# A change to a kernel

A Trainium2 kernel in raw Bass. Each change is traced through the code before it is run; then its result is given, and at the end why.

## The inputs

From the reference program:

~~~python
D_MODEL = 1024
BATCH = 1
SEQ = 512
DEPTH = 1
GRID_W = 64
CTX_LEN = 256
N_HEADS = 8
QK_NOPE_DIM = 64
QK_ROPE_DIM = 32
V_HEAD_DIM = 64
Q_LORA_RANK = 384
KV_LORA_RANK = 256
ROPE_THETA = 10000.0
CONV_DIM = 512
CONV_WIDTH = 3
D_FF = 2816
Q_BLOCK = 128
EPS = 1e-6
ATTN_DIM = N_HEADS * V_HEAD_DIM
KV_END = KV_LORA_RANK
KR_END = KV_END + QK_ROPE_DIM
Q_END = KR_END + Q_LORA_RANK
CX_END = Q_END + CONV_DIM
CB_END = CX_END + CONV_DIM
CC_END = CB_END + CONV_DIM
GA_END = CC_END + D_MODEL
GC_END = GA_END + D_MODEL
IN_COLS = GC_END
kernel_name = 'hybrid_mla_shortconv_convffn_dit_block'
_drawn_inputs = setup_inputs
def setup_inputs(seed: int = 0) -> dict:
    key = jax.random.key(seed)
    ks = jax.random.split(key, 24)
    L, D = DEPTH, D_MODEL
    def nrm(k, shape, fan_in, gain=1.0):
        return jax.random.normal(k, shape, jnp.float32) * (gain * fan_in ** -0.5)
    def norm_gain(k, shape):
        return 1.0 + 0.05 * jax.random.normal(k, shape, jnp.float32)
    def bias(k, shape):
        return 0.02 * jax.random.normal(k, shape, jnp.float32)
    return {
        'x': jax.random.normal(ks[0], (BATCH, SEQ, D), jnp.float32),
        'c': jax.random.normal(ks[1], (BATCH, D), jnp.float32),
        'ctx': jax.random.normal(ks[2], (BATCH, CTX_LEN, D), jnp.float32),
        'c_ctx': jax.random.normal(ks[3], (D,), jnp.float32),
        'w_ada': nrm(ks[4], (L, D, 6 * D), D, 0.5),
        'b_ada': bias(ks[5], (L, 6 * D)),
        'norm1_g': norm_gain(ks[6], (L, D)),
        'w_in': nrm(ks[7], (L, D, IN_COLS), D),
        'q_norm_g': norm_gain(ks[8], (L, Q_LORA_RANK)),
        'kv_norm_g': norm_gain(ks[9], (L, KV_LORA_RANK)),
        'w_uq': nrm(ks[10], (L, Q_LORA_RANK, N_HEADS * (QK_NOPE_DIM + QK_ROPE_DIM)), Q_LORA_RANK),
        'w_ukv': nrm(ks[11], (L, KV_LORA_RANK, N_HEADS * (QK_NOPE_DIM + V_HEAD_DIM)), KV_LORA_RANK),
        'conv_w': nrm(ks[12], (L, CONV_WIDTH, CONV_DIM), CONV_WIDTH),
        'conv_b': bias(ks[13], (L, CONV_DIM)),
        'w_attn_out': nrm(ks[14], (L, ATTN_DIM, D), ATTN_DIM),
        'w_conv_out': nrm(ks[15], (L, CONV_DIM, D), CONV_DIM),
        'w_o': nrm(ks[16], (L, D, D), D),
        'norm2_g': norm_gain(ks[17], (L, D)),
        'w_up': nrm(ks[18], (L, D, 2 * D_FF), D),
        'ffn_conv_w': nrm(ks[19], (L, CONV_WIDTH, 2 * D_FF), CONV_WIDTH),
        'ffn_conv_b': bias(ks[20], (L, 2 * D_FF)),
        'w_down': nrm(ks[21], (L, D_FF, D), D_FF),
        'final_g': norm_gain(ks[22], (D,)),
    }
def setup_inputs(seed=0):
    import zlib
    import numpy as np
    out = dict(_drawn_inputs(seed))
    spreads = {}
    factors = {'ctx': 8.0,
     'c_ctx': 4.159,
     'norm1_g': 3.045,
     'q_norm_g': 8.0,
     'kv_norm_g': 8.0,
     'w_uq': 4.16,
     'conv_b': 26.147,
     'norm2_g': 3.579,
     'ffn_conv_b': 8.0}
    for name, (base, spread) in spreads.items():
        noise = np.random.default_rng([zlib.crc32(name.encode()), seed]).standard_normal(out[name].shape)
        drawn = base * np.exp(spread * noise) if base else spread * noise
        out[name] = __import__('jax').numpy.asarray(drawn.astype(out[name].dtype))
    for name, factor in factors.items():
        out[name] = (out[name] * factor).astype(out[name].dtype)
    return out
~~~

## The kernel

This version passes the check below. Parts that the changes do not touch are left out, as marked.

~~~python
from contextlib import ExitStack
import numpy as np
import concourse.bass as bass
from concourse import mybir
F32 = mybir.dt.float32
F32R = mybir.dt.float32r
ACT = mybir.ActivationFunctionType
ALU = mybir.AluOpType
AX = mybir.AxisListType
P = 128
D = 1024
T = 512
C = 256
K = T + C
GRID_W = 64
HEADS = 8
NOPE, ROPE, VDIM = 64, 32, 64
QK = NOPE + ROPE
QR, KVR = 384, 256
CONV = 512
FF = 2816
# ... lines 22 to 30 left out
DT = D // P
QT, KVT, CT, FT = QR // P, KVR // P, CONV // P, FF // P
TT, CTT, KT = T // P, C // P, K // P
SCALE = float(QK) ** -0.5
SLOTS = 4
UNIT = 1024
BANK = 512
R_C, R_CC, R_BADA, R_N1, R_N2, R_FG = 0, 8, 16, 64, 72, 80
R_QG = 88
R_KVG = R_QG + QT
R_CB = R_KVG + KVT
R_CW = R_CB + CT
R_END0 = R_CW + 3 * CT
R_FW = P
R_FB = R_FW + 6 * FT
R_END = R_FB + 2 * FT
U_ADA = 0
U_Q = U_ADA + 2 * DT
U_KV = U_Q + QT
U_KR = U_KV + KVT
U_UQ = U_KR + 1
U_V = U_UQ + HEADS // 2
U_N = U_V + 1
U_CONV = U_N + 1
# ... lines 55 to 60 left out
def build(nc, x, c, ctx, c_ctx, w_ada, b_ada, norm1_g, w_in, q_norm_g, kv_norm_g, w_uq, w_ukv, conv_w,
# ... lines 62 to 64 left out
    with stack:
        def sem(name):
            return stack.enter_context(nc.semaphore(name))
        def sb(name, shape, dt=F32, scope=stack):
            return scope.enter_context(nc.sbuf_tensor(name, shape, dt))
# ... lines 70 to 74 left out
        work = sb("work", [P, 6, T])
        tab = sb("tab", [P, T])
        ident = sb("ident", [P, P])
        ones = sb("ones", [P, P])
        eps = sb("eps", [P, 1])
        prm = sb("prm", [P, R_END])
# ... lines 81 to 83 left out
        cvec = sb("cvec", [P, DT, 2])
        small = sb("small", [P, 32])
        early = ExitStack()
        xt = sb("xt", [P, KT, D], scope=early)
# ... lines 88 to 90 left out
        chi = sb("chi", [P, DT, C], F32R, scope=early)
        clo = sb("clo", [P, DT, C], F32R, scope=early)
        xnT = sb("xnT", [P, DT, K], scope=early)
        ht = sb("ht", [P, 2, K], scope=early)
        early.close()
        att = ExitStack()
        qhi = sb("qhi", [P, HEADS, T], F32R, scope=att)
        qlo = sb("qlo", [P, HEADS, T], F32R, scope=att)
# ... lines 99 to 105 stand in the diff
        ptlo = sb("ptlo", [P, KT, T], F32R, scope=att)
        ckhi = sb("ckhi", [P, KVT, K], F32R, scope=att)
        cklo = sb("cklo", [P, KVT, K], F32R, scope=att)
        khi = sb("khi", [P, 2, K], F32R, scope=att)
        klo = sb("klo", [P, 2, K], F32R, scope=att)
        vs = sb("vs", [P, KT, HEADS, 2 * VDIM], F32R, scope=att)
        pr = ExitStack()
        ckraw = sb("ckraw", [P, KVT, K], scope=pr)
# ... lines 114 to 142 left out
        ps = stack.enter_context(nc.psum_tensor("ps", [P, 8, BANK], F32))
        def wide(bank):
            return ps[:, bank:bank + 2, :].rearrange("p b n -> p (b n)")[:, 0:K]
        raw_loaded = [sem(f"raw_loaded{s}") for s in range(SLOTS)]
        w_hi, w_lo, w_used = sem("w_hi"), sem("w_lo"), sem("w_used")
        S = {}
        def s(name):
            if name not in S:
                S[name] = sem(name)
            return S[name]
        def wait(e, semaphore, value):
            if not (isinstance(value, int) and value <= 0):
                e.wait_ge(semaphore, value)
# ... lines 156 to 170 left out
        def column_tile(slot, w, c0, kt=DT):
# ... lines 172 to 183 left out
        def plain(t, slot, n=UNIT):
# ... lines 185 to 199 left out
        def split_hi(act, u, slot):
            arrived(act, u, slot)
            wait(act, w_used, u - SLOTS + 1)
            rv, hv, _ = views(u, slot)
            for n, (r, h) in enumerate(zip(rv, hv)):
                ins = nc.scalar.activation(h, r, ACT.Copy)
            ins.then_inc(w_hi, 1)
        def split_lo(e, u, slot, engine=None):
            e.wait_ge(w_hi, u + 1)
            rv, hv, lv = views(u, slot)
            for r, h, l in zip(rv, hv, lv):
                ins = (engine or nc.gpsimd).tensor_tensor(out=l, in0=r, in1=h.bitcast(F32), op=ALU.subtract)
            ins.then_inc(w_lo, 1)
# ... lines 213 to 219 left out
        def keys_ready(e, pair, part):
            if (pair, part) == (HEADS // 2 - 1, 1):
                used(e, U_N)
            else:
                e.wait_ge(s("k_ps"), 2 * pair + part + 1)
        flat = work[:].rearrange("p a n -> p (a n)")
        sqk = [flat[:, m * K:(m + 1) * K] for m in range(2)]
        def qval(h):
            return (work[:, 3, :], qtmp[:])[h % 2]
        def probs(g):
            if g % 3 < 2:
                return prob[:, g % 3, :]
            return flat[:, 2 * T:2 * T + K]
        kraw = flat[:, 2 * T + K:2 * T + 2 * K]
        def neg_max(g):
            return small[:, 14 + g % 4:15 + g % 4]
# ... lines 236 to 243 stand in the diff
            pe.matmul(o, l[0], r[0], start=start, stop=False)
            pe.matmul(o, l[0], r[1], start=False, stop=False)
            return pe.matmul(o, l[1], r[0], start=False, stop=stop)
        def project(pe, o, slot, hi, lo, kt=DT, k0=0, start=True, stop=True):
            for k in range(kt):
                last = mm3(pe, o, (tile_of(whi, slot, k0 + k), tile_of(wlo, slot, k0 + k)),
                           (hi[:, k, :], lo[:, k, :]), start and k == 0, stop and k == kt - 1)
            return last
        def x3_add(dve, d):
            dve.wait_ge(s("x3_sq"), d + 1)
            if d == 0:
                nc.vector.tensor_copy(work[:, 2, :], work[:, 0, :]).then_inc(s("x3_ssq"), 1)
            else:
                dve.wait_ge(s("x3_ssq"), d)
                nc.vector.tensor_tensor(out=work[:, 2, :], in0=work[:, 2, :], in1=work[:, d % 2, :], op=ALU.add).then_inc(s("x3_ssq"), 1)
# ... lines 259 to 268 stand in the diff
            for m in range(KVT):
                u = U_KV + m
                load(sp, u, u % SLOTS, column_tile(u % SLOTS, w_in, m * P))
            kr = raw[:, U_KR % SLOTS, 0:DT * QK].rearrange("p (k n) -> p k n", n=QK)
            load(sp, U_KR, U_KR % SLOTS, [(kr[:, k:k + 4, :], rows_of(w_in, k, k + 4, KR_END - QK, QK)) for k in (0, 4)])
            for m in range(4):
                slot = (U_UQ + m) % SLOTS
                view = raw[:, slot, 0:2 * QT * QK].rearrange("p (k h n) -> p k h n", k=QT, n=QK)
                load(sp, U_UQ + m, slot, [(view[:, :, h, :], rows_of(w_uq, 0, QT, (2 * m + h) * QK, QK)) for h in (0, 1)])
# ... lines 278 to 284 left out
            def load_ada2(n, k, g):
# ... lines 286 to 288 left out
                rows = w_ada[k * P:(k + 1) * P, :] if isinstance(k, int) else w_ada[bass.ds(k * P, P), :]
# ... lines 290 to 327 left out
            for n in range(2):
                sp.wait_ge(s("y_act"), TT * (n + 1))
                sp.wait_ge(s("y_dve"), 3 * (n + 1))
                sp.dma_start(out_v[:, :, n * 512:(n + 1) * 512], yo[:, :, n * 512:(n + 1) * 512]).then_inc(s("stored"), 16)
            sp.wait_ge(s("stored"), 32)
        @block.gpsimd
        def _(pool):
            nc.gpsimd.memset(ident[:], 0.0).then_inc(s("consts"), 1)
            nc.gpsimd.memset(ones[:], 1.0).then_inc(s("consts"), 1)
            nc.gpsimd.memset(eps[:], EPS).then_inc(s("consts"), 1)
            pool.wait_ge(s("consts"), 3)
# ... lines 339 to 356 stand in the diff
                src = kraw[h % 2 * NOPE:(h % 2 + 1) * NOPE, :]
                nc.gpsimd.tensor_scalar(khi[0:NOPE, h % 2, :], src, 1.0, None, ALU.mult).then_inc(s("k_hi"), 1)
                if h % 2 == 0:
                    pool.wait_ge(s("k_hi"), h + 1)
                    nc.gpsimd.tensor_tensor(out=klo[0:NOPE, 0, :], in0=src, in1=khi[0:NOPE, 0, :].bitcast(F32),
                                            op=ALU.subtract).then_inc(s("k_lo_even"), 1)
            def diagonals(h):
                pool.wait_ge(s("rsum"), h + 1)
                wait(pool, s("r_ps"), h)
                nc.gpsimd.tensor_tensor(out=diag.rearrange("p (t n) -> p t n", n=P), in0=ident[:].unsqueeze(1).to_broadcast([P, TT, P]),
                                        in1=inv_sum.unsqueeze(2).to_broadcast([P, TT, P]), op=ALU.mult).then_inc(s("diag"), 1)
# ... lines 368 to 392 left out
            pool.wait_ge(s("o_lo"), HEADS)
            for u in range(U_CONV + 4, U_MERGE):
                split_lo(pool, u, u % SLOTS)
            with pool.Fori(0, (U_DOWN - U_MERGE) // 4) as i:
                for n in range(4):
                    split_lo(pool, U_MERGE + 4 * i + n, n)
            with pool.Fori(0, FT // 4) as i:
                for n in range(4):
                    split_lo(pool, U_DOWN + 4 * i + n, n)
            for k in range(FT // 4 * 4, FT):
# ... lines 403 to 436 stand in the diff
                                     .rearrange("p (k n) -> p k n", n=P), ACT.Copy).then_inc(s("xT_act"), 1)
            for u in range(U_ADA, U_Q):
                split_hi(act, u, u % SLOTS)
                if u % 2 == 1 and u // 2 < KT:
                    t = u // 2
                    act.wait_ge(s(f"x_loaded{t}"), 16)
                    wait(act, s("x_ssq"), t)
                    nc.scalar.activation(ht[:].rearrange("p a n -> p (a n)")[:, 0:D], xt[:, t, :], ACT.Square,
                                         accum_out=small[:, t:t + 1]).then_inc(s("x_ssq"), 1)
                    act.wait_ge(s("x_ssq"), t + 1)
                    nc.scalar.activation(small[:, 8 + t:9 + t], small[:, t:t + 1], ACT.Sqrt, bias=eps[:, 0:1],
                                         scale=1.0 / D).then_inc(s("x_rms"), 1)
# ... lines 449 to 451 left out
            split_hi(act, U_Q + 1, (U_Q + 1) % SLOTS)
            used(act, U_Q - 1)
            nc.scalar.activation(rows1[:, 0:D], ps[0:4, 0:2, :].rearrange("p b n -> p (b n)"), ACT.Copy).then_inc(s("rows1_act"), 1)
            split_hi(act, U_Q + 2, (U_Q + 2) % SLOTS)
            act.wait_ge(s("mods1"), 8)
            for n in range(2 * DT):
                k, (lo, hi, to, g, m) = n % DT, ((0, T, hhi, 0, mod), (T, K, chi, 1, modc))[n // DT]
                nc.scalar.activation(to[:, k, :], xnT[:, k, lo:hi], ACT.Identity, bias=m[:, k:k + 1],
# ... lines 460 to 497 stand in the diff
                else:
# ... lines 499 to 516 stand in the diff
                act.wait_ge(s("pv_ps"), 2 * h + 2)
                wait(act, s("o_sum"), h)
                nc.scalar.activation(work[r, 0, :], ps[VDIM:P, 7, :], ACT.Copy).then_inc(s("o_part"), 1)
            def output_hi(h):
                r = slice((h % 2) * VDIM, (h % 2 + 1) * VDIM)
                act.wait_ge(s("o_val"), h + 1)
                nc.scalar.activation(qhi[r, h // 2 * 2, :], work[r, 1, :], ACT.Copy).then_inc(s("o_hi"), 1)
# ... lines 524 to 547 left out
            for j in range(CT):
# ... lines 549 to 556 left out
                nc.scalar.activation(y, work[:, 3 * (j % 2) + 1, :], ACT.Identity, bias=prm[:, R_CB + j:R_CB + j + 1],
                                     scale=prm[:, R_CW + CT + j:R_CW + CT + j + 1]).then_inc(s("c_mid"), 1)
# ... lines 559 to 596 left out
            for k in range(DT):
                act.wait_ge(s("h2_t"), k + 1)
                nc.scalar.activation(hhi[:, k, :], work[:, k % 2, :], ACT.Identity,
                                     bias=mod[:, 3 * DT + k:3 * DT + k + 1]).then_inc(s("h2_hi"), 1)
            def up(i, first):
                for jj in range(2):
                    j = 2 * i + jj
                    for n in range(2):
# ... lines 605 to 609 left out
                        nc.scalar.activation(work[:, 3 * jj + n, :], ps[:, 2 * jj + n, :], ACT.Identity,
                                             bias=col(prm, R_FB + n * FT + j),
                                             scale=col(prm, R_FW + 2 * FT + n * FT + j)).then_inc(s("up_mid"), 1)
# ... lines 613 to 626 left out
            for d in range(DT):
                act.wait_ge(s("x3_sum"), d + 1)
                wait(act, s("x3_ssq"), d - 1)
                nc.scalar.activation(work[:, d % 2, :], x2T[:, d, :], ACT.Square).then_inc(s("x3_sq"), 1)
                nc.scalar.activation(yT[:, d, :], x2T[:, d, :], ACT.Copy, scale=prm[:, R_FG + d:R_FG + d + 1]).then_inc(s("y_t"), 1)
            act.wait_ge(s("x3stat_ps"), 1)
            nc.scalar.activation(small[:, 0:TT], ps[:, 7, 0:TT], ACT.Sqrt, bias=eps[:, 0:1], scale=1.0 / D).then_inc(s("x3_rms"), 1)
            for d in (3, 7):
                act.wait_ge(s("x3_rinv"), 1)
                act.wait_ge(s("y_ps"), d + 1)
                for t in range(TT):
                    nc.scalar.activation(yo[:, t, d * P:(d + 1) * P], ps[:, d, t * P:(t + 1) * P], ACT.Copy,
# ... lines 639 to 646 stand in the diff
                dve.wait_ge(s("xT_ps"), t + 1)
                nc.vector.tensor_copy(xnT[:, 0:4, t * P:(t + 1) * P], ps[:, 4 + 2 * (t % 2), :]
                                      .rearrange("p (k n) -> p k n", n=P)).then_inc(s("xT_dve"), 1)
            for u in range(U_ADA, U_Q):
                split_lo(dve, u, u % SLOTS, nc.vector)
                if u % 2 == 1 and u // 2 < KT:
                    t = u // 2
                    dve.wait_ge(s("x_rms"), t + 1)
                    nc.vector.reciprocal(small[:, 24 + t:25 + t], small[:, 8 + t:9 + t]).then_inc(s("x_rinv"), 1)
                    dve.wait_ge(s("x_rinv"), t + 1)
# ... lines 657 to 665 stand in the diff
            dve.wait_ge(s("mods1"), 2)
            for n, m in enumerate((mod[:, 0:2 * DT], modc[:])):
                nc.vector.tensor_tensor(out=m, in0=cols[:, 2 + n, :], in1=m, op=ALU.add).then_inc(s("mods1"), 1)
            dve.wait_ge(s("mods1"), 4)
            for g, m in ((0, mod), (1, modc)):
                nc.vector.scalar_tensor_tensor(out=gain[:, g, :], in0=m[:, DT:2 * DT], scalar=1.0, in1=prm[:, R_N1:R_N1 + DT],
                                               op0=ALU.add, op1=ALU.mult).then_inc(s("mods1"), 2)
            for n in range(2 * DT):
                k, (lo, hi, dst, src) = n % DT, ((0, T, hlo, hhi), (T, K, clo, chi))[n // DT]
                dve.wait_ge(s("h_t"), n + 1)
                dve.wait_ge(s("h_hi"), n + 1)
                nc.vector.tensor_tensor(out=dst[:, k, :], in0=ht[:, n % 2, lo:hi], in1=src[:, k, :].bitcast(F32),
# ... lines 678 to 751 stand in the diff
                nc.vector.reciprocal(inv_sum, exp_sum(TT * h, TT)).then_inc(s("rsum"), 1)
            def output_value(h):
                r = slice((h % 2) * VDIM, (h % 2 + 1) * VDIM)
                dve.wait_ge(s("o_part"), h + 1)
                wait(dve, s("o_lo"), h)
                nc.vector.tensor_tensor(out=work[r, 1, :], in0=ps[0:VDIM, 7, :], in1=work[r, 0, :], op=ALU.add).then_inc(s("o_sum"), 1)
# ... lines 758 to 769 stand in the diff
                if g + 2 < HEADS * TT:
                    maxima(g + 2)
                if t == 2:
                    inverse(h)
                dve.wait_ge(s("pt_hi"), 2 * g + 1)
                nc.vector.tensor_tensor(out=ptlo[:, 0:4, t * P:(t + 1) * P], in0=ps[:, 4, :].rearrange("p (k n) -> p k n", n=P),
                                        in1=pthi[:, 0:4, t * P:(t + 1) * P].bitcast(F32), op=ALU.subtract).then_inc(s("pt_lo0"), 1)
# ... lines 777 to 905 left out
            nc.vector.reciprocal(small[:, 4:4 + TT], small[:, 0:TT]).then_inc(s("x3_rinv"), 1)
            dve.wait_ge(s("x3_rinv"), 1)
            inv = small[:, 4:4 + TT].unsqueeze(2).to_broadcast([P, TT, P])
            for d in (0, 1, 2, 4, 5, 6):
                dve.wait_ge(s("y_ps"), d + 1)
                nc.vector.tensor_tensor(out=yo[:, :, d * P:(d + 1) * P], in0=ps[:, d, :].rearrange("p (t n) -> p t n", n=P),
                                        in1=inv, op=ALU.mult).then_inc(s("y_dve"), 1)
# ... lines 913 to 920 stand in the diff
            for u in range(U_ADA, U_Q):
                k, half = (u - U_ADA) // 2, (u - U_ADA) % 2
                unit(u)
                for b in range(2):
                    for w in (whi, wlo):
                        last = pe.matmul(ps[:, 2 * half + b, :], chl[:, k, :], tile_of(w, u % SLOTS, b, 512),
                                         start=k == 0 and w is whi, stop=k == DT - 1 and w is wlo)
                last.then_inc(w_used, 1)
                t = u // 2
                if u % 2 == 1 and t < KT:
                    pe.wait_ge(s("x_norm"), t + 1)
                    wait(pe, s("xT_dve"), t - 1)
                    wait(pe, s("xT_act"), t - 1)
                    for m in range(DT):
# ... lines 935 to 961 stand in the diff
                if n == 0:
                    pe.wait_ge(s("h_lo"), 2 * DT)
# ... lines 964 to 980 stand in the diff
                wait(pe, s("q_nope"), h - 3)
                slot = (U_UQ + h // 2) % SLOTS
                for k in range(QT):
                    w = tuple(t[:, slot, (2 * k + h % 2) * P:(2 * k + h % 2 + 1) * P] for t in (whi, wlo))
                    last = mm3(pe, ps[:, 4 + h % 4, :], w, (cqhi[:, k, :], cqlo[:, k, :]), k == 0, k == QT - 1)
                last.then_inc(s("q_ps") if h % 2 == 0 else w_used, 1)
            def keys(pair, part):
                lo, hi = ((0, T), (T, K))[part]
                slot = U_N % SLOTS
                wait(pe, s("k_raw"), 2 * pair + part)
                wait(pe, s("o_val"), 2 * pair - 2)
                for k in range(KVT):
# ... lines 993 to 1019 stand in the diff
                    last = mm3(pe, ps[:, 2 * (g % 2) + bank, 0:hi - lo], q,
                               (khi[0:QK, h % 2, lo:hi], klo[0:QK, h % 2, lo:hi]), True, True)
                last.then_inc(s("s_ps"), 1)
            def transposes(g):
                pe.wait_ge(s("p_exp"), g + 1)
                for half, lo, hi in ((0, 0, 4), (1, 4, KT)):
                    wait(pe, s("pt_lo" if half else "pt_lo0"), g)
                    for kt in range(lo, hi):
                        last = pe.transpose(ps[:, 4 + half, (kt - lo) * P:(kt - lo + 1) * P], probs(g)[:, kt * P:(kt + 1) * P], ident[:])
                    last.then_inc(s("t_ps" if half else "t_ps0"), 1)
            def output(h, half):
# ... lines 1031 to 1033 left out
                for kt in range(KT):
                    for n, p_ in enumerate((pthi, ptlo)):
                        last = pe.matmul(ps[:, 7, q], vs[:, kt, h, :], p_[:, kt, q], start=kt == 0 and n == 0,
# ... lines 1037 to 1184 left out
    table = np.zeros((2, 2, 2, axis // 2, T), np.float32)
    for a, at in enumerate((t // GRID_W, t % GRID_W)):
        ang = (inv[:, None] * at[None, :].astype(np.float32)).astype(np.float32)
        table[0, a] = np.cos(ang)
        table[1, a, 0] = -np.sin(ang)
        table[1, a, 1] = np.sin(ang)
# ... lines 1191 to 1208 left out
~~~

## The check

Each version is built for the chip and then run in the instruction-level simulator with its race detector on. The run must end, and the outputs must be finite and agree with the reference within bounds. A version can fail by a data race, a semaphore race, a deadlock, NaN or inf, wrong values, a read of memory that it has not written, or a refusal by the build. The simulator fills memory that was never written with NaN and refuses most reads of bytes that still belong to an earlier tile. The race detector takes semaphore waits and drains, with what follows from them, as order. Queue order serves between TensorE's matmuls and transposes, except in the row-tile case below; on another engine it does not order a compute instruction's write after an earlier compute instruction's read, whatever the distance. It also counts as data races, when nothing orders them, two engines on one PSUM bank and 32-partition quadrant, reads included; two matmuls from different row tiles of one tiling mode into one bank and quadrant; and two Pool instructions in which different Q7 cores both read or both write the same 16 partitions, the cores being counted from each operand's start partition. A wait on an engine's compute instruction covers its earlier compute instructions. Most reads of SBUF or PSUM bytes last written under another tensor's name are refused, padding included.

## Change 1, to the kernel above

~~~diff
--- before.py
+++ after.py
@@ -99,7 +99,8 @@
         cq = ExitStack()
         cqhi = sb("cqhi", [P, QT, T], F32R, scope=cq)
         cqlo = sb("cqlo", [P, QT, T], F32R, scope=cq)
-        cqraw = sb("cqraw", [P, QT, T], scope=cq)
+        krot = sb("krot", [P, K], scope=cq)
+        krot2 = sb("krot2", [P, T], scope=cq)
         qtmp = sb("qtmp", [P, T], scope=cq)
         cq.close()
         pthi = sb("pthi", [P, KT, T], F32R, scope=att)
@@ -236,8 +237,12 @@
         def exp_sum(g, n=1):
             return small[:, 18 + g % 8:18 + g % 8 + n]
         inv_sum = small[:, 8:8 + TT]
+        q_rms = small[:, 4:4 + TT]
+        q_scale = small[:, 26:26 + TT]
+        def neg_bias(g):
+            return small[:, g % 4:g % 4 + 1]
         diag = work[:, 5, :]
-        G = flat[:, 0:3 * P].rearrange("p (g n) -> p g n", n=P)
+        G = flat[:, 0:4 * P].rearrange("p (g n) -> p g n", n=P)
         def tile_of(t, slot, k, n=P):
             return t[:, slot, k * n:(k + 1) * n]
         def mm3(pe, o, l, r, start, stop):
@@ -259,10 +264,32 @@
         block = stack.enter_context(nc.Block())
         @block.sync
         def _(sp):
+            def rows_to(g, r0, a, n):
+                sp.dma_start(G[r0:r0 + n, g, :], a).then_inc(s("prm_loaded" if g == 0 else "prm_ffn_loaded"), 16)
+            fw = ffn_conv_w.rearrange("k (r n) -> (k r) n", n=P)
+            small_loads = [
+                (0, R_BADA - 16, b_ada.rearrange("(r n) -> r n", n=P), 48),
+                (0, R_N1 - 16, norm1_g.rearrange("(r n) -> r n", n=P), DT),
+                (0, R_N2 - 16, norm2_g.rearrange("(r n) -> r n", n=P), DT),
+                (0, R_FG - 16, final_g.rearrange("(r n) -> r n", n=P), DT),
+                (0, R_QG - 16, q_norm_g.rearrange("(r n) -> r n", n=P), QT),
+                (0, R_KVG - 16, kv_norm_g.rearrange("(r n) -> r n", n=P), KVT),
+                (0, R_CB - 16, conv_b.rearrange("(r n) -> r n", n=P), CT),
+                (0, R_CW - 16, conv_w.rearrange("k (r n) -> (k r) n", n=P), 3 * CT),
+                (1, 0, fw[0:P, :], P),
+                (2, 0, fw[P:6 * FT, :], 6 * FT - P),
+                (2, 6 * FT - P, ffn_conv_b.rearrange("(r n) -> r n", n=P), 2 * FT)]
             for u in range(U_ADA, U_Q):
                 k, at = (u - U_ADA) // 2, (u - U_ADA) % 2 * D
                 load(sp, u, u % SLOTS, [(raw[:, u % SLOTS, n:n + 512], w_ada[k * P:(k + 1) * P, at + n:at + n + 512])
                                         for n in (0, 512)])
+                if u % 2 == 1 and u // 2 < KT:
+                    t = u // 2
+                    rows = x[t * P:(t + 1) * P, :] if t < TT else ctx[(t - TT) * P:(t - TT + 1) * P, :]
+                    sp.dma_start(xt[:, t, :], rows).then_inc(s(f"x_loaded{t}"), 16)
+                if u >= 5:
+                    rows_to(*small_loads[u - 5])
+            sp.dma_start(tab[64:P, :], rope_tab).then_inc(s("tab_loaded"), 16)
             for m in range(QT):
                 u = U_Q + m
                 load(sp, u, u % SLOTS, column_tile(u % SLOTS, w_in, KR_END + m * P))
@@ -339,18 +366,25 @@
             nc.gpsimd.affine_select(out=ident[:], in_=ident[:], compare_op=ALU.not_equal, fill=1.0, base=0,
                                     pattern=[[-1, P]], channel_multiplier=1).then_inc(s("consts"), 1)
             nc.gpsimd.memset(chl[:].bitcast(F32), 0.0).then_inc(s("chl_zero"), 1)
+            pool.wait_ge(w_lo, U_Q + 1)
+            split_lo(pool, U_Q + 1, (U_Q + 1) % SLOTS)
             pool.wait_ge(s("mods1"), 8)
             for n in range(2 * DT):
                 k, (lo, hi, g, m) = n % DT, ((0, T, 0, mod), (T, K, 1, modc))[n // DT]
                 wait(pool, s("h_lo"), n - 1)
                 nc.gpsimd.tensor_scalar(ht[:, n % 2, lo:hi], xnT[:, k, lo:hi], gain[:, g, k:k + 1],
                                         m[:, k:k + 1], ALU.mult, ALU.add).then_inc(s("h_t"), 1)
-                if n == 4:
-                    pool.wait_ge(w_lo, U_Q)
-                if n in (4, 8, 11, 14):
-                    split_lo(pool, U_Q + (4, 8, 11, 14).index(n), (U_Q + (4, 8, 11, 14).index(n)) % SLOTS)
-            for u in range(U_Q + 4, U_CONV):
+                if n in (7, 11):
+                    split_lo(pool, U_Q + 2 + (7, 11).index(n), (U_Q + 2 + (7, 11).index(n)) % SLOTS)
+            for u in range(U_Q + 4, U_V):
                 split_lo(pool, u, u % SLOTS)
+            for h in range(HEADS):
+                pool.wait_ge(s("q_hi"), h + 1)
+                nc.gpsimd.tensor_tensor(out=qlo[0:QK, h, :], in0=qval(h)[0:QK, :], in1=qhi[0:QK, h, :].bitcast(F32),
+                                        op=ALU.subtract).then_inc(s("q_lo"), 1)
+                if h in (1, 3):
+                    split_lo(pool, U_V + h // 2, (U_V + h // 2) % SLOTS)
+            pool.wait_ge(s("q_lo"), HEADS)
             def keys_split(h):
                 pool.wait_ge(s("k_raw"), h // 2 * 2 + 2)
                 wait(pool, s("s_ps"), TT * (h - 1))
@@ -403,34 +437,16 @@
                 split_lo(pool, U_DOWN + k, k % 4)
         @block.scalar
         def _(act):
-            def rows_to(g, r0, a, n):
-                act.dma_start(G[r0:r0 + n, g, :], a).then_inc(s("prm_loaded" if g == 0 else "prm_ffn_loaded"), 16)
-            rows_to(0, R_C, c.rearrange("a (r n) -> (a r) n", n=P), 8)
-            rows_to(0, R_CC, c_ctx.rearrange("(r n) -> r n", n=P), 8)
-            rows_to(0, R_BADA, b_ada.rearrange("(r n) -> r n", n=P), 48)
-            rows_to(0, R_N1, norm1_g.rearrange("(r n) -> r n", n=P), DT)
-            rows_to(0, R_N2, norm2_g.rearrange("(r n) -> r n", n=P), DT)
-            rows_to(0, R_FG, final_g.rearrange("(r n) -> r n", n=P), DT)
-            rows_to(0, R_QG, q_norm_g.rearrange("(r n) -> r n", n=P), QT)
-            rows_to(0, R_KVG, kv_norm_g.rearrange("(r n) -> r n", n=P), KVT)
-            rows_to(0, R_CB, conv_b.rearrange("(r n) -> r n", n=P), CT)
-            rows_to(0, R_CW, conv_w.rearrange("k (r n) -> (k r) n", n=P), 3 * CT)
-            for t in range(TT):
-                act.dma_start(xt[:, t, :], x[t * P:(t + 1) * P, :]).then_inc(s(f"x_loaded{t}"), 16)
-            for t in range(CTT):
-                act.dma_start(xt[:, TT + t, :], ctx[t * P:(t + 1) * P, :]).then_inc(s(f"x_loaded{TT + t}"), 16)
-            fw = ffn_conv_w.rearrange("k (r n) -> (k r) n", n=P)
-            rows_to(1, 0, fw[0:P, :], P)
-            rows_to(2, 0, fw[P:6 * FT, :], 6 * FT - P)
-            rows_to(2, 6 * FT - P, ffn_conv_b.rearrange("(r n) -> r n", n=P), 2 * FT)
-            act.dma_start(tab[64:P, :], rope_tab).then_inc(s("tab_loaded"), 16)
-            act.wait_ge(s("prm"), 1)
-            nc.scalar.activation(cvec[:].rearrange("p k s -> p s k"), prm[:, 0:2 * DT].rearrange("p (s k) -> p s k", k=DT),
+            for n, v in enumerate((c.rearrange("a (r n) -> (a r) n", n=P), c_ctx.rearrange("(r n) -> r n", n=P))):
+                act.dma_start(G[n * DT:(n + 1) * DT, 3, :], v).then_inc(s("c_loaded"), 16)
+            act.wait_ge(s("consts"), 4)
+            nc.scalar.activation(small[:, 30:31], eps[:, 0:1], ACT.Silu).then_inc(s("table"), 1)
+            act.wait_ge(s("c_ps"), 1)
+            nc.scalar.activation(cvec[:].rearrange("p k s -> p s k"), ps[:, 7, 0:2 * DT].rearrange("p (s k) -> p s k", k=DT),
                                  ACT.Silu).then_inc(s("cvec"), 1)
             act.wait_ge(s("cvec"), 1)
             act.wait_ge(s("chl_zero"), 1)
             nc.scalar.activation(chl[:, :, 0:2], cvec[:], ACT.Copy).then_inc(s("chl_hi"), 1)
-            act.wait_ge(s("consts"), 4)
             def xT_copy(t):
                 act.wait_ge(s("xT_ps"), t + 1)
                 nc.scalar.activation(xnT[:, 4:8, t * P:(t + 1) * P], ps[:, 5 + 2 * (t % 2), :]
@@ -460,38 +476,44 @@
                                      scale=gain[:, g, k:k + 1]).then_inc(s("h_hi"), 1)
                 if n == DT - 1:
                     split_hi(act, U_KV, U_KV % SLOTS)
+            def keys_raw(pair, part):
+                lo, hi = ((0, T), (T, K))[part]
+                keys_ready(act, pair, part)
+                wait(act, s("k_lo_even"), pair)
+                wait(act, s("k_lo_odd"), pair)
+                nc.scalar.activation(kraw[:, lo:hi], ps[:, 6, 0:hi - lo], ACT.Copy).then_inc(s("k_raw"), 1)
             for m in range(QT):
                 used(act, U_Q + m)
                 nc.scalar.activation(work[:, 3 + m, :], ps[:, m, :], ACT.Square).then_inc(s("p_sq"), 1)
-                nc.scalar.activation(cqraw[:, m, :], ps[:, m, :], ACT.Copy).then_inc(s("p_raw"), 1)
+                nc.scalar.activation(cqhi[:, m, :], ps[:, m, :], ACT.Copy, scale=prm[:, R_QG + m:R_QG + m + 1]).then_inc(s("cq_hi"), 1)
                 split_hi(act, U_KV + 1 + m, (U_KV + 1 + m) % SLOTS)
             act.wait_ge(s("qstat_ps"), 1)
-            nc.scalar.activation(work[:, 4, :], ps[:, 3, :], ACT.Sqrt, bias=eps[:, 0:1], scale=1.0 / QR).then_inc(s("q_rms"), 1)
+            nc.scalar.activation(q_rms, ps[:, 3, 0:TT], ACT.Sqrt, bias=eps[:, 0:1], scale=1.0 / QR).then_inc(s("q_rms"), 1)
             for m in range(KVT):
                 used(act, U_KV + m)
                 nc.scalar.activation(sqk[m], wide(4 + 2 * m), ACT.Square).then_inc(s("p_sq"), 1)
                 nc.scalar.activation(ckraw[:, m, :], wide(4 + 2 * m), ACT.Copy).then_inc(s("p_raw"), 1)
                 split_hi(act, U_UQ + 1 + m, (U_UQ + 1 + m) % SLOTS)
-                if m == 0:
-                    for mm in range(QT):
-                        act.wait_ge(s("cq_t"), mm + 1)
-                        nc.scalar.activation(cqhi[:, mm, :], cqraw[:, mm, :], ACT.Copy).then_inc(s("cq_hi"), 1)
-            split_hi(act, U_UQ + 3, (U_UQ + 3) % SLOTS)
             act.wait_ge(s("kstat_ps"), 1)
             nc.scalar.activation(sqk[1], wide(2), ACT.Sqrt, bias=eps[:, 0:1], scale=1.0 / KVR).then_inc(s("k_rms"), 1)
+            nc.scalar.activation(small[:, 31:32], eps[:, 0:1], ACT.Exp).then_inc(s("table"), 1)
+            split_hi(act, U_UQ + 3, (U_UQ + 3) % SLOTS)
             for h in range(HEADS):
                 query_ready(act, h)
                 wait(act, s("q_lo"), h - 1)
-                nc.scalar.activation(qval(h)[0:NOPE, :], ps[0:NOPE, 4 + h % 4, :], ACT.Copy, scale=SCALE).then_inc(s("q_nope"), 1)
+                nc.scalar.activation(qval(h)[0:NOPE, :], ps[0:NOPE, 4 + h % 4, :], ACT.Copy).then_inc(s("q_nope"), 1)
                 act.wait_ge(s("q_rope"), 3 * h + 3)
                 act.wait_ge(s("q_nope"), h + 1)
                 nc.scalar.activation(qhi[0:QK, h, :], qval(h)[0:QK, :], ACT.Copy).then_inc(s("q_hi"), 1)
                 if h in (1, 3):
                     split_hi(act, U_V + h // 2, (U_V + h // 2) % SLOTS)
-                if h == 3:
+                if h == 2:
                     for m in range(KVT):
                         act.wait_ge(s("ck_t"), m + 1)
                         nc.scalar.activation(ckhi[:, m, :], ckraw[:, m, :], ACT.Copy).then_inc(s("ck_hi"), 1)
+            act.wait_ge(s("q_lo"), HEADS - 1)
+            keys_raw(0, 0)
+            keys_raw(0, 1)
             for kt in range(KT):
                 if kt < KT - 1:
                     act.wait_ge(s("v_ps"), kt + 1)
@@ -499,18 +521,10 @@
                     used(act, U_V)
                 nc.scalar.activation(vs[:, kt, :, 0:VDIM], ps[:, kt % 4, :].rearrange("p (h n) -> p h n", n=VDIM),
                                      ACT.Copy).then_inc(s("v_hi"), 1)
-            def keys_raw(pair, part):
-                lo, hi = ((0, T), (T, K))[part]
-                keys_ready(act, pair, part)
-                wait(act, s("k_lo_even"), pair)
-                wait(act, s("k_lo_odd"), pair)
-                nc.scalar.activation(kraw[:, lo:hi], ps[:, 6, 0:hi - lo], ACT.Copy).then_inc(s("k_raw"), 1)
-            keys_raw(0, 0)
-            keys_raw(0, 1)
             def exps(g):
-                act.wait_ge(s("nmax"), g + 1)
+                act.wait_ge(s("nbias"), g + 1)
                 wait(act, s("t_ps"), g - 2)
-                nc.scalar.activation(probs(g), wide(2 * (g % 2)), ACT.Exp, bias=neg_max(g), scale=1.0,
+                nc.scalar.activation(probs(g), wide(2 * (g % 2)), ACT.Exp, bias=neg_bias(g), scale=q_scale[:, g % TT:g % TT + 1],
                                      accum_out=exp_sum(g)).then_inc(s("p_exp"), 1)
             def output_part(h):
                 r = slice((h % 2) * VDIM, (h % 2 + 1) * VDIM)
@@ -639,8 +653,6 @@
                                          scale=small[:, 4 + t:5 + t]).then_inc(s("y_act"), 1)
         @block.vector
         def _(dve):
-            dve.wait_ge(s("prm_ps"), 1)
-            nc.vector.tensor_copy(prm[:, 0:R_END0], ps[:, 7, 0:R_END0]).then_inc(s("prm"), 1)
             dve.wait_ge(s("chl_hi"), 1)
             nc.vector.tensor_tensor(out=chl[:, :, 2:4], in0=cvec[:], in1=chl[:, :, 0:2].bitcast(F32), op=ALU.subtract).then_inc(s("chl_lo"), 1)
             def xT_copy(t):
@@ -657,9 +669,13 @@
                     nc.vector.tensor_scalar(xt[:, t, :], xt[:, t, :], small[:, 24 + t:25 + t], None, ALU.mult).then_inc(s("x_norm"), 1)
                 if u % 2 == 1 and 1 <= u // 2 <= KT:
                     xT_copy(u // 2 - 1)
+            split_lo(dve, U_Q, U_Q % SLOTS, nc.vector)
+            dve.wait_ge(s("prm_ps"), 1)
+            nc.vector.tensor_copy(prm[:, 2 * DT:R_END0], ps[:, 7, 0:R_END0 - 2 * DT]).then_inc(s("prm"), 1)
             used(dve, U_Q - 1)
             nc.vector.tensor_copy(rows1[:, D:2 * D], ps[0:4, 2:4, :].rearrange("p b n -> p (b n)")).then_inc(s("rows1_dve"), 1)
             dve.wait_ge(s("cols1_ps"), 1)
+            dve.wait_ge(s("prm"), 1)
             cols = ps[:, 4, 0:8 * DT].rearrange("p (m s) -> p s m", s=4)
             for n, m in enumerate((mod[:, 0:2 * DT], modc[:])):
                 nc.vector.tensor_tensor(out=m, in0=cols[:, n, :], in1=prm[:, R_BADA:R_BADA + 2 * DT], op=ALU.add).then_inc(s("mods1"), 1)
@@ -678,74 +694,74 @@
                                         op=ALU.subtract).then_inc(s("h_lo"), 1)
             dve.wait_ge(s("prm_ffn_ps"), 1)
             nc.vector.tensor_copy(prm[:, R_FW:R_END], ps[:, 7, R_FW:R_END]).then_inc(s("prm_ffn"), 1)
-            for m in range(1, QT):
-                dve.wait_ge(s("p_sq"), m + 1)
-                wait(dve, s("q_sum"), m - 1)
-                nc.vector.tensor_tensor(out=work[:, 3, :], in0=work[:, 3, :], in1=work[:, 3 + m, :], op=ALU.add).then_inc(s("q_sum"), 1)
-            dve.wait_ge(s("q_rms"), 1)
-            nc.vector.reciprocal(work[:, 5, :], work[:, 4, :]).then_inc(s("q_rinv"), 1)
-            dve.wait_ge(s("q_rinv"), 1)
-            for m in range(QT):
-                nc.vector.scalar_tensor_tensor(out=cqraw[:, m, :], in0=cqraw[:, m, :], scalar=prm[:, R_QG + m:R_QG + m + 1],
-                                               in1=work[:, 5, :], op0=ALU.mult, op1=ALU.mult).then_inc(s("cq_t"), 1)
             for m in range(QT):
                 dve.wait_ge(s("cq_hi"), m + 1)
-                nc.vector.tensor_tensor(out=cqlo[:, m, :], in0=cqraw[:, m, :], in1=cqhi[:, m, :].bitcast(F32),
-                                        op=ALU.subtract).then_inc(s("cq_lo"), 1)
+                nc.vector.scalar_tensor_tensor(out=cqlo[:, m, :], in0=ps[:, m, :], scalar=prm[:, R_QG + m:R_QG + m + 1],
+                                               in1=cqhi[:, m, :].bitcast(F32), op0=ALU.mult, op1=ALU.subtract).then_inc(s("cq_lo"), 1)
+                if m >= 1:
+                    dve.wait_ge(s("p_sq"), m + 1)
+                    wait(dve, s("q_sum"), m - 1)
+                    nc.vector.tensor_tensor(out=work[:, 3, :], in0=work[:, 3, :], in1=work[:, 3 + m, :], op=ALU.add).then_inc(s("q_sum"), 1)
+            dve.wait_ge(s("q_rms"), 1)
+            nc.vector.reciprocal(q_scale, q_rms).then_inc(s("q_rinv"), 1)
+            dve.wait_ge(s("q_rinv"), 1)
+            nc.vector.tensor_scalar(q_scale, q_scale, SCALE, None, ALU.mult).then_inc(s("q_rinv"), 1)
             dve.wait_ge(s("p_sq"), QT + 2)
             nc.vector.tensor_tensor(out=sqk[0], in0=sqk[0], in1=sqk[1], op=ALU.add).then_inc(s("k_ssq"), 1)
+            dve.wait_ge(s("k_rms"), 1)
+            nc.vector.reciprocal(sqk[0], sqk[1]).then_inc(s("k_rinv"), 1)
             used(dve, U_KR)
             dve.wait_ge(s("tab_loaded"), 16)
-            kr = work[NOPE:QK, 3:5, :].rearrange("p a n -> p (a n)")
-            tmp = work[NOPE:QK, 5, :]
+            kr, tmp = krot[NOPE:QK, :], krot2[NOPE:QK, :]
             nc.vector.tensor_tensor(out=kr[:, 0:T], in0=ps[NOPE:QK, 0, :], in1=tab[NOPE:QK, :], op=ALU.mult).then_inc(s("kr"), 1)
             nc.vector.tensor_tensor(out=tmp, in0=ps[QK:P, 0, :], in1=tab[QK:P, :], op=ALU.mult).then_inc(s("kr"), 1)
             nc.vector.tensor_copy(kr[:, T:K], ps[NOPE:QK, 1, 0:C]).then_inc(s("kr"), 1)
             dve.wait_ge(s("kr"), 3)
             nc.vector.tensor_tensor(out=kr[:, 0:T], in0=kr[:, 0:T], in1=tmp, op=ALU.add).then_inc(s("kr"), 1)
-            dve.wait_ge(s("kr"), 4)
-            for b in range(2):
-                nc.vector.tensor_copy(khi[NOPE:QK, b, :], kr[:, 0:K]).then_inc(s("kr"), 1)
-            dve.wait_ge(s("kr"), 6)
-            for b in range(2):
-                nc.vector.tensor_tensor(out=klo[NOPE:QK, b, :], in0=kr[:, 0:K], in1=khi[NOPE:QK, b, :].bitcast(F32),
+            def rotary_key_split(b):
+                dve.wait_ge(s("kr"), 4)
+                nc.vector.tensor_copy(khi[NOPE:QK, b, :], kr).then_inc(s("kr"), 1)
+                dve.wait_ge(s("kr"), 5 + 2 * b)
+                nc.vector.tensor_tensor(out=klo[NOPE:QK, b, :], in0=kr, in1=khi[NOPE:QK, b, :].bitcast(F32),
                                         op=ALU.subtract).then_inc(s("kr"), 1)
-            dve.wait_ge(s("kr"), 8)
             def value_lo(kt):
                 dve.wait_ge(s("v_hi"), kt + 1)
                 nc.vector.tensor_tensor(out=vs[:, kt, :, VDIM:], in0=ps[:, kt % 4, :].rearrange("p (h n) -> p h n", n=VDIM),
                                         in1=vs[:, kt, :, 0:VDIM].bitcast(F32), op=ALU.subtract).then_inc(s("v_lo"), 1)
+            def keys_lo(h):
+                dve.wait_ge(s("k_hi"), h + 1)
+                nc.vector.tensor_tensor(out=klo[0:NOPE, 1, :], in0=kraw[NOPE:P, :], in1=khi[0:NOPE, 1, :].bitcast(F32),
+                                        op=ALU.subtract).then_inc(s("k_lo_odd"), 1)
             for h in range(HEADS):
                 r1, r2 = work[NOPE:QK, 4, :], work[NOPE:QK, 5, :]
                 query_ready(dve, h)
                 wait(dve, s("q_rope"), 3 * h)
                 for n, (r, at) in enumerate(((r1, NOPE), (r2, QK))):
-                    nc.vector.scalar_tensor_tensor(out=r, in0=ps[at:at + ROPE, 4 + h % 4, :], scalar=SCALE, in1=tab[at:at + ROPE, :],
-                                                   op0=ALU.mult, op1=ALU.mult).then_inc(s("q_rope"), 1)
+                    nc.vector.tensor_tensor(out=r, in0=ps[at:at + ROPE, 4 + h % 4, :], in1=tab[at:at + ROPE, :],
+                                            op=ALU.mult).then_inc(s("q_rope"), 1)
                 dve.wait_ge(s("q_rope"), 3 * h + 2)
                 wait(dve, s("q_lo"), h - 1)
                 nc.vector.tensor_tensor(out=qval(h)[NOPE:QK, :], in0=r1, in1=r2, op=ALU.add).then_inc(s("q_rope"), 1)
-                dve.wait_ge(s("q_hi"), h + 1)
-                nc.vector.tensor_tensor(out=qlo[0:QK, h, :], in0=qval(h)[0:QK, :], in1=qhi[0:QK, h, :].bitcast(F32),
-                                        op=ALU.subtract).then_inc(s("q_lo"), 1)
-                if h == 1:
-                    dve.wait_ge(s("k_rms"), 1)
-                    nc.vector.reciprocal(sqk[0], sqk[1]).then_inc(s("k_rinv"), 1)
+                if h < KVT:
                     dve.wait_ge(s("k_rinv"), 1)
-                    for m in range(KVT):
-                        nc.vector.scalar_tensor_tensor(out=ckraw[:, m, :], in0=ckraw[:, m, :], scalar=prm[:, R_KVG + m:R_KVG + m + 1],
-                                                       in1=sqk[0], op0=ALU.mult, op1=ALU.mult).then_inc(s("ck_t"), 1)
-                if h == 4:
-                    for m in range(KVT):
-                        dve.wait_ge(s("ck_hi"), m + 1)
-                        nc.vector.tensor_tensor(out=cklo[:, m, :], in0=ckraw[:, m, :], in1=ckhi[:, m, :].bitcast(F32),
-                                                op=ALU.subtract).then_inc(s("ck_lo"), 1)
+                    nc.vector.scalar_tensor_tensor(out=ckraw[:, h, :], in0=ckraw[:, h, :], scalar=prm[:, R_KVG + h:R_KVG + h + 1],
+                                                   in1=sqk[0], op0=ALU.mult, op1=ALU.mult).then_inc(s("ck_t"), 1)
+                if h in (3, 4):
+                    m = h - 3
+                    dve.wait_ge(s("ck_hi"), m + 1)
+                    nc.vector.tensor_tensor(out=cklo[:, m, :], in0=ckraw[:, m, :], in1=ckhi[:, m, :].bitcast(F32),
+                                            op=ALU.subtract).then_inc(s("ck_lo"), 1)
+            for b in range(2):
+                rotary_key_split(b)
+            keys_lo(1)
             for kt in range(KT):
                 value_lo(kt)
             def maxima(g):
                 dve.wait_ge(s("s_ps"), g + 1)
                 wait(dve, s("p_exp"), g - 3)
                 nc.vector.reduce_max(neg_max(g), wide(2 * (g % 2)), AX.X, negate=True).then_inc(s("nmax"), 1)
+                dve.wait_ge(s("nmax"), g + 1)
+                nc.vector.tensor_tensor(out=neg_bias(g), in0=neg_max(g), in1=q_scale[:, g % TT:g % TT + 1], op=ALU.mult).then_inc(s("nbias"), 1)
             def inverse(h):
                 dve.wait_ge(s("p_exp"), TT * (h + 1))
                 wait(dve, s("diag"), h)
@@ -758,12 +774,7 @@
                 dve.wait_ge(s("o_sum"), h + 1)
                 dve.wait_ge(s("r_ps"), h + 1)
                 nc.vector.tensor_tensor(out=work[r, 1, :], in0=ps[r, 6, :], in1=work[r, 1, :], op=ALU.mult).then_inc(s("o_val"), 1)
-            def keys_lo(h):
-                dve.wait_ge(s("k_hi"), h + 1)
-                nc.vector.tensor_tensor(out=klo[0:NOPE, 1, :], in0=kraw[NOPE:P, :], in1=khi[0:NOPE, 1, :].bitcast(F32),
-                                        op=ALU.subtract).then_inc(s("k_lo_odd"), 1)
             maxima(0)
-            keys_lo(1)
             maxima(1)
             for g in range(HEADS * TT):
                 h, t = g // TT, g % TT
@@ -913,8 +924,8 @@
         @block.tensor
         def _(pe):
             pe.wait_ge(s("consts"), 4)
-            pe.wait_ge(s("prm_loaded"), 16 * 10)
-            pe.transpose(ps[:, 7, 0:R_END0], G[0:R_END0, 0, :], ident[0:R_END0, 0:R_END0]).then_inc(s("prm_ps"), 1)
+            pe.wait_ge(s("c_loaded"), 32)
+            pe.transpose(ps[:, 7, 0:2 * DT], G[0:2 * DT, 3, :], ident[0:2 * DT, 0:2 * DT]).then_inc(s("c_ps"), 1)
             pe.wait_ge(s("chl_lo"), 1)
             def unit(u):
                 pe.wait_ge(w_lo, u + 1)
@@ -935,27 +946,31 @@
                         last = pe.transpose(ps[:, 4 + 2 * (t % 2) + m // 4, (m % 4) * P:(m % 4 + 1) * P],
                                             xt[:, t, m * P:(m + 1) * P], ident[:])
                     last.then_inc(s("xT_ps"), 1)
+                if u == U_Q - 2:
+                    pe.wait_ge(s("prm_loaded"), 16 * 8)
+                    pe.wait_ge(s("xT_act"), KT)
+                    n = R_END0 - 2 * DT
+                    pe.transpose(ps[:, 7, 0:n], G[0:n, 0, :], ident[0:n, 0:n]).then_inc(s("prm_ps"), 1)
             pe.wait_ge(s("rows1_act"), 1)
             pe.wait_ge(s("rows1_dve"), 1)
             pe.wait_ge(s("xT_dve"), KT)
             for m in range(2 * DT):
                 last = pe.transpose(ps[:, 4, 4 * m:4 * m + 4], rows1[:, m * P:(m + 1) * P], ident[0:4, 0:4])
             last.then_inc(s("cols1_ps"), 1)
-            pe.wait_ge(s("xT_act"), KT)
+            pe.wait_ge(s("prm"), 1)
             pe.wait_ge(s("prm_ffn_loaded"), 16 * 3)
             pe.transpose(ps[:, 7, P:2 * P], G[:, 1, :], ident[:])
             n = R_END - 2 * P
             pe.transpose(ps[:, 7, 2 * P:R_END], G[0:n, 2, :], ident[0:n, 0:n]).then_inc(s("prm_ffn_ps"), 1)
-            for k in range(DT):
-                pe.wait_ge(s("h_lo"), k + 1)
-                for m in range(QT):
-                    u = U_Q + m
-                    if k == 0:
-                        unit(u)
+            for m in range(QT):
+                u = U_Q + m
+                unit(u)
+                for k in range(DT):
+                    if m == 0:
+                        pe.wait_ge(s("h_lo"), k + 1)
                     last = mm3(pe, ps[:, m, :], (tile_of(whi, u % SLOTS, k), tile_of(wlo, u % SLOTS, k)),
                                (hhi[:, k, :], hlo[:, k, :]), k == 0, k == DT - 1)
-                    if k == DT - 1:
-                        last.then_inc(w_used, 1)
+                last.then_inc(w_used, 1)
             for n, u in enumerate((U_KV, U_KV + 1, U_KR)):
                 bank = (4, 6, 0)[n]
                 unit(u)
@@ -964,17 +979,19 @@
                 if n == 1:
                     pe.wait_ge(s("prm_ffn"), 1)
                     pe.wait_ge(s("q_sum"), QT - 1)
-                    pe.matmul(ps[:, 3, :], ones[:], work[:, 3, :], start=True, stop=True).then_inc(s("qstat_ps"), 1)
+                    for t in range(TT):
+                        last = pe.matmul(ps[:, 3, t:t + 1], work[:, 3, t * P:(t + 1) * P], ones[:, 0:1], start=True, stop=True)
+                    last.then_inc(s("qstat_ps"), 1)
                 if n == 2:
-                    pe.wait_ge(s("p_raw"), QT)
+                    pe.wait_ge(s("cq_lo"), QT)
                 project(pe, ps[:, bank + 1, 0:C], u % SLOTS, chi, clo)
+                if n == 2:
+                    pe.wait_ge(s("k_ssq"), 1)
+                    pe.wait_ge(s("q_rms"), 1)
+                    pe.matmul(ps[:, 3, 0:C], ones[:], sqk[0][:, T:K], start=True, stop=True)
+                    pe.matmul(ps[:, 2, :], ones[:], sqk[0][:, 0:T], start=True, stop=True).then_inc(s("kstat_ps"), 1)
                 project(pe, ps[:, bank, :], u % SLOTS, hhi, hlo).then_inc(w_used, 1)
-            pe.wait_ge(s("k_ssq"), 1)
-            pe.wait_ge(s("q_rms"), 1)
-            pe.matmul(ps[:, 3, 0:C], ones[:], sqk[0][:, T:K], start=True, stop=True)
-            pe.matmul(ps[:, 2, :], ones[:], sqk[0][:, 0:T], start=True, stop=True).then_inc(s("kstat_ps"), 1)
-            pe.wait_ge(s("cq_lo"), QT)
-            pe.wait_ge(s("p_raw"), QT + KVT)
+            pe.wait_ge(s("p_raw"), KVT)
             for h in range(HEADS):
                 unit(U_UQ + h // 2)
                 wait(pe, s("q_rope"), 3 * (h - 3))
@@ -993,27 +1010,31 @@
                     w = tuple(t[:, slot, k * 512 + pair * P:k * 512 + (pair + 1) * P] for t in (whi, wlo))
                     last = mm3(pe, ps[:, 6, 0:hi - lo], w, (ckhi[:, k, lo:hi], cklo[:, k, lo:hi]), k == 0, k == KVT - 1)
                 last.then_inc(w_used if (pair, part) == (HEADS // 2 - 1, 1) else s("k_ps"), 1)
-            unit(U_V)
             pe.wait_ge(s("ck_lo"), KVT)
             pe.wait_ge(s("k_rms"), 1)
-            pe.wait_ge(s("kr"), 8)
-            slot = U_V % SLOTS
-            for kt in range(KT):
+            pe.wait_ge(s("kr"), 4)
+            pe.wait_ge(s("q_rope"), 3 * (HEADS - 1))
+            pe.wait_ge(s("q_nope"), HEADS - 1)
+            unit(U_N)
+            def values(kt):
+                slot = U_V % SLOTS
                 wait(pe, s("v_lo"), kt - 3)
                 for k in range(KVT):
                     last = mm3(pe, ps[:, kt % 4, :], (ckhi[:, k, kt * P:(kt + 1) * P], cklo[:, k, kt * P:(kt + 1) * P]),
                                (tile_of(whi, slot, k, 512), tile_of(wlo, slot, k, 512)), k == 0, k == KVT - 1)
                 last.then_inc(s("v_ps") if kt < KT - 1 else w_used, 1)
-            unit(U_N)
-            pe.wait_ge(s("q_lo"), HEADS - 1)
             keys(0, 0)
+            values(0)
             keys(0, 1)
+            for kt in range(1, KT):
+                values(kt)
             def scores(g):
                 h, t = g // TT, g % TT
                 wait(pe, s("p_exp"), g - 1)
                 if g == 0:
                     pe.wait_ge(s("q_lo"), HEADS)
                     pe.wait_ge(s("v_lo"), KT)
+                    pe.wait_ge(s("kr"), 8)
                 pe.wait_ge(s(("k_lo_even", "k_lo_odd")[h % 2]), h // 2 + 1)
                 q = tuple(x_[0:QK, h, t * P:(t + 1) * P] for x_ in (qhi, qlo))
                 for bank, lo, hi in ((1, T, K), (0, 0, T)):
~~~

### Trace

1. The diff, hunk by hunk.
- `cqraw` goes; `krot`, `krot2` take its place.
- `q_rms` (small 4:8), `q_scale` (26:30) and `neg_bias` (0:4) are new; G gains a fourth column group.
- Small, x and tab loads move to SP.
- Pool: unit order changes, and it takes over `q_lo`.
- ACT: c loads alone, dummy Silu/Exp, unnormalised `cqhi`, `keys_raw(0,*)` before the value copies, scaled exps.
- DVE: U_Q split, shifted prm copy, `cqlo` from PSUM, key rotation in `krot`, `neg_bias`.
- PE: c transpose, late prm transpose, m-outer Q projection, per-token statistic, kstat inside U_KR, keys interleaved with values.

2. Parameter rows. R_END0 = 88+3+2+4+12 = 109, so n = 93. The eight g=0 loads fill rows 0..92, and prm[:,16:109] takes them. U_Q = 16; u = 5..15 covers the eleven entries. Waits: 128 for g=0, 48 for ffn, three loads. ffn rows in group 2: 48 = R_END-256. `prm[:,0:16]` is now unwritten; its printed reader, cvec, reads `ps[:,7,0:2*DT]`. G group 3 is flat 384:512, inside work row 0 and disjoint from groups 0..2.

3. Bank 7 early. PE writes c and ACT reads it. The xT transpose at t=1 writes bank 7; PE has passed `chl_lo`, which follows `chl_hi` and cvec. At u=14 PE waits `xT_act` 6, so ACT has left bank 7. The ffn transpose then waits `prm` 1. Could u=14 stall for ever? Its loads are issued on SP by u=12, before anything that needs unit 14; ACT's copy of t=5 needs xT_ps 6, from u=11. No cycle shows, though ACT's loop tail is left out.

4. Unit counts. DVE gives w_lo 17, Pool waits `U_Q + 1` = 17 and gives 18. The Pool splits at n=7 and n=11 are units 18 and 19. ACT splits 18 before the h loop and 19 at its n=7. PE m=0 needs h_lo 8; m=2 needs w_lo 19, from Pool after h_t 8. Pool then takes 20..25, then 26 at h=1 and 27 at h=3. ACT split of 26 needs w_used 23, given by query h=1; 27 needs 24, given by h=3. The increments of w_lo by two engines are ordered by the wait for 17. The ACT split of U_Q lies in left-out lines.

5. Small columns. `x_rinv` used 24..29, overlapping `q_scale`. The last x read gave x_norm; PE waited for it, and DVE reaches `q_scale` after `q_rms`, which follows PE. `exp_sum` spans 18..25, `neg_max` 14..17, inv_sum 8..11, dummies 30 and 31: disjoint. `q_rms` at 4:8 overlays x_ssq 4,5, whose ACT reads precede x_rms, x_norm and mods1, which ACT waited on.

6. Is `q_scale` read before its second write ends? maxima has no q_rinv 2 wait. DVE waits on `kr` 3 and 4, incremented by its later instructions, and a wait covers earlier ones. ACT's `nbias` wait carries the same order. For `neg_bias(4)`: DVE waits p_exp 1, exps(0) done. Within maxima, `nmax` g+1 is awaited before the product.

7. Arithmetic. `work[:, 3, t*P:(t+1)*P]` stationary and `ones[:,0:1]` moving give a [128,1] sum per token, matching score partitions; g%TT is t. A positive scale commutes with the max, and 1/rms and SCALE appear once, having left `q_nope` and `q_rope`. `cqlo` = ps*g - cqhi, one PSUM input and SBUF `cqhi`: legal. Four start=True columns in bank 3 accumulate nothing, so cleared bits do no harm.

8. Bank reads in Q. DVE waits cq_hi m+1, after ACT's Square and Copy of bank m; ACT goes on to another bank. PE waits `cq_lo` 3 before U_KR writes banks 1 and 0. kstat writes bank 3 after `q_rms` and bank 2 after `cq_lo` 3 and q_sum 2 (hence p_sq 3). `k_ssq` needs p_sq 5, which ACT gives after units 19 and 20 only, so putting it before U_KR's w_used forms no cycle; split 25 needs w_used 22 and comes after kstat.

9. Overlays. `cqhi` and `cqlo` are now written sooner than before, while `chi`/`clo` are being read. In words: qhi 0..4096, qlo to 8192, cqhi to 9728, cqlo to 11264, krot to 12032, krot2 to 12544, qtmp to 13056. Early begins with xt to 6144, but lines 88 to 90 before chi are left out, so the overlap cannot be summed. The earlier version wrote cqhi after used(U_KV) with `clo` still read for U_KV+1 and U_KR, and its cqlo also had no wait for those projections; an overlap with chi/clo there would already be an unordered pair. It wrote 11264..12800 after the same `used(act, U_Q + m)` waits, so xnT and ht, which follow chi and clo, likely do not begin lower than that. What remains below is xt and the hidden tensors; any row or c tensor there is read by PE before U_Q completes. `krot` is written only after used(U_KR), with partitions 64:96 written before reading.

10. Queries. Pool reads qval(h) after q_hi h+1, for which ACT held q_rope 3h+3 and q_nope h+1. ACT and DVE rewrite at h after q_lo h-1, the reader of h-2. ck: DVE h=0,1 give ck_t; ACT at h=2 gives ck_hi; DVE at 3,4 waits for it. No loop.

11. Does `keys_raw(0,*)` trample work rows 3 and 4? kraw is flat 1792:2560. The last even qval is h=6, and q_lo 7 covers it. r1 of h=7 is covered by ACT's q_rope 24. The rotated key no longer sits there. Bank 6 held query 6; PE waits q_rope 21 and q_nope 7 first.

12. Interleave. keys(0,0), values(0) needing no v_lo, keys(0,1) after k_raw 1, then values 1..5; values(4) needs v_lo 1. ACT does keys_raw twice before v_hi. DVE does `keys_lo(1)`, needing k_hi 2, before value_lo(0). Pool's keys_split(1) needs only k_raw 2, as its s_ps wait is zero at h=1; the Pool call order is in left-out lines. Nothing printed holds it behind scores. Bank 0/1 reads by kr end at kr 3, covered by the awaited kr 4; banks 2/3 by k_rms.

13. kr counts: b=0 gives 5, 6; b=1 waits 7 after its copy, gives 8. scores(0) waits 8. ptlo overlays krot and qtmp; its first write waits pt_hi, after transposes and scores(0), hence kr 8 and q_lo 8.

14. `keys_lo` has SBUF inputs in quadrants 2 and 0, which the Trainium skill's VectorE page warns can hang with a later DVE instruction. The next, value_lo, has one SBUF input and a PSUM one, with no second SBUF read; the reduce after the value copies has none either.

15. No fault was found in printed lines. The riskiest new access is the early kraw write over work rows 3 and 4, closed by `act.wait_ge(s("q_lo"), HEADS - 1)`. Residual doubt lies in hidden lines: the early layout and the Pool call order. The forecast is a pass.

Verdict before the run: it passes the check (chance of passing: 82 in 100).

### Result

The version passed the check.

## Why change 1 passed

A near version failed with a data race:

~~~text
RaceCondition: Single-core race (core 0)
WRITE(work) without proper synchronization with prior op READ(work) which is Pool instruction #54, but this WRITE is only synchronized with Pool instructions through #53.
Prior Instruction I-775 :  PL TensorTensor wait:S[q_hi]>=7 out=[dt.float32r@qlo_set+3072:[[4096, 96], [1, 512]]] in=[dt.float32@work_set+1536:[[3072, 96], [1, 512]], dt.float32@qhi_set+3072:[[4096, 96], [1, 512]]] op=AluOpType.subtract  update:S[q_lo]++1
Current Instruction I-1186 : ACT Activation wait:S[k_ps]>=1 out=[dt.float32@work_set+1792:[[3072, 128], [1, 512]]] in=[dt.float32@ps_set+3072:[[4096, 128], [1, 512]], 0, 1, 0] func=ActivationFunctionType.Copy  update:S[k_raw]++1
~~~

From that version to this one:

~~~diff
--- before.py
+++ after.py
@@ -512,4 +512,5 @@
                         act.wait_ge(s("ck_t"), m + 1)
                         nc.scalar.activation(ckhi[:, m, :], ckraw[:, m, :], ACT.Copy).then_inc(s("ck_hi"), 1)
+            act.wait_ge(s("q_lo"), HEADS - 1)
             keys_raw(0, 0)
             keys_raw(0, 1)
~~~

The easiest place to break is the first raw-key copy. `kraw` covers flat words 1792 to 2560 of `work`. `qval(6)` is row 3, words 1536 to 2048, so 256 words are shared. The change gives the `q_lo` subtractions to Pool, and for h = 6 Pool reads that row. It also removes PE's `pe.wait_ge(s("q_lo"), HEADS - 1)` before `keys(0, 0)`, whose order used to reach ACT through `k_ps`. PE's new waits on `q_rope` and `q_nope` do not cover Pool's read.

The line that replaces it is `act.wait_ge(s("q_lo"), HEADS - 1)`: seven increments, the seventh from h = 6. The near version differs only by that line. Its message names I-775, Pool's subtraction waiting `q_hi`>=7 and reading `work` at 1536, and I-1186, ACT's copy writing `work` at 1792. ACT was synchronised only through Pool #53, in keeping with its loop wait at h = 7, `wait(act, s("q_lo"), h - 1)`, for six increments.

h = 7 needs no eighth: `qval(7)` is `qtmp`, and ACT has already waited `q_rope` 24 for the `r1` read in row 4. The rule comes from the check and the message: a write must be ordered after another engine's read. A chip run of the near version was not run.

The trace in hindsight. The forecast was right. Step 11 decided it: range 1792:2560, last even query 6, seven `q_lo` increments, and `q_rope` 24 for h = 7 all recount correctly. Step 15 named the very line that the near version lacks. Step 9 rested on left-out allocations before `chi` and on inference from the earlier version; the pass settles that layout for the simulator. Step 12 left the Pool call order open and steps 3 and 4 left parts of ACT's early order open; the pass shows that no deadlock arises there. Whether the pair of step 14 can hang on the chip the pass does not settle.

To carry over. When a subtraction moves to another engine and a PE wait that carried its order is removed, compare the flat ranges of the next tensor overlaid on its input, and find the wait that orders the overwriting engine after the last read, by its exact count.
